# Expert 0's gate and up weight split and expert 1's weight loads moved into the routing stage, and the first residual tiles of the combine stage prefetched during the experts stage

A Trainium2 kernel in raw Bass, reviewed for correctness before it was run.

## The reference

~~~python
import math
import jax, jax.numpy as jnp
from jax import lax
import numpy as np
D_MODEL = 1024
BATCH = 1
SEQ = 1024
DEPTH = 1
DEC_BATCH = 8
DEC_SEQ = 4
PAST_LEN = 2048
PAGE_SIZE = 128
HEAD_DIM = 64
ATTN_HEADS = D_MODEL // HEAD_DIM
KV_HEADS = ATTN_HEADS // 4
GQA_GROUP = ATTN_HEADS // KV_HEADS
WINDOW = 128
N_BUCKETS = 32
MAX_DISTANCE = 128
RET_HEADS = 4
RET_DV = D_MODEL // RET_HEADS
RET_DK = RET_DV // 2
RET_CHUNK = 128
ROPE_BASE = 10000.0
IN_WIDTH = (ATTN_HEADS + 2 * KV_HEADS) * HEAD_DIM + RET_HEADS * (2 * RET_DK + 2 * RET_DV) + 2 * D_MODEL
N_GROUPS = 4
EXPERTS_PER_GROUP = 8
N_EXPERTS = N_GROUPS * EXPERTS_PER_GROUP
TOP_K = 2
EXPERT_FF = D_MODEL // 2
MOE_BLOCK = 128
NORM_EPS = 1e-6
NEG_INF = -1e30
kernel_name = 'hybrid_swa_sink_retention_hmoe_step'
def rms_norm(x, gain):
    x32 = x.astype(jnp.float32)
    y = x32 * lax.rsqrt(jnp.mean(x32 * x32, axis=-1, keepdims=True) + NORM_EPS)
    return (y * gain.astype(jnp.float32)).astype(x.dtype)
def t5_causal_bucket(dist):
    max_exact = N_BUCKETS // 2
    d_f = jnp.maximum(dist, 1).astype(jnp.float32)
    large = max_exact + (jnp.log(d_f / max_exact) / math.log(MAX_DISTANCE / max_exact)
                         * (N_BUCKETS - max_exact)).astype(jnp.int32)
    large = jnp.minimum(large, N_BUCKETS - 1)
    return jnp.where(dist < max_exact, dist, large)
def banded_sink_attention(q, k, v, k_hist, v_hist, hist_valid, sink, rel_bias):
    B, L = q.shape[:2]
    lq = min(WINDOW, L)
    nb = L // lq
    lk = WINDOW + lq
    qb = q.reshape(B, nb, lq, KV_HEADS, GQA_GROUP, HEAD_DIM)
    kb = k.reshape(B, nb, lq, KV_HEADS, HEAD_DIM)
    vb = v.reshape(B, nb, lq, KV_HEADS, HEAD_DIM)
    if nb == 1:
        k_prev, v_prev = k_hist[:, None], v_hist[:, None]
    else:
        k_prev = jnp.concatenate([k_hist[:, None], kb[:, :-1]], axis=1)
        v_prev = jnp.concatenate([v_hist[:, None], vb[:, :-1]], axis=1)
    k_ctx = jnp.concatenate([k_prev, kb], axis=2)
    v_ctx = jnp.concatenate([v_prev, vb], axis=2)
    prev_ok = (jnp.arange(nb) > 0) | hist_valid
    key_ok = jnp.concatenate([jnp.broadcast_to(prev_ok[:, None], (nb, WINDOW)),
                              jnp.ones((nb, lq), dtype=bool)], axis=1)
    dist = jnp.arange(lq)[:, None] + WINDOW - jnp.arange(lk)[None, :]
    band = (dist >= 0) & (dist < WINDOW)
    bias = rel_bias.astype(jnp.float32)[t5_causal_bucket(jnp.clip(dist, 0, WINDOW - 1))]
    bias = jnp.transpose(bias, (2, 0, 1)).reshape(KV_HEADS, GQA_GROUP, lq, lk)
    sink32 = sink.astype(jnp.float32).reshape(KV_HEADS, GQA_GROUP)[None, :, :, None, None]
    scale = HEAD_DIM ** -0.5
    def block(args):
        qn, kn, vn, ok = args
        s = jnp.einsum('bqhgd,bkhd->bhgqk', qn, kn).astype(jnp.float32) * scale + bias
        s = jnp.where(band & ok[None, :], s, NEG_INF)
        m = jnp.maximum(jnp.max(s, axis=-1, keepdims=True), sink32)
        p = jnp.exp(s - m)
        p = p / (jnp.sum(p, axis=-1, keepdims=True) + jnp.exp(sink32 - m))
        return jnp.einsum('bhgqk,bkhd->bqhgd', p.astype(vn.dtype), vn)
    out = lax.map(block, (jnp.moveaxis(qb, 1, 0), jnp.moveaxis(k_ctx, 1, 0),
                          jnp.moveaxis(v_ctx, 1, 0), key_ok))
    return jnp.moveaxis(out, 0, 1).reshape(B, L, ATTN_HEADS * HEAD_DIM)
def rotary(x, pos):
    half = x.shape[-1] // 2
    inv = ROPE_BASE ** (-jnp.arange(half, dtype=jnp.float32) * 2.0 / x.shape[-1])
    ang = pos.astype(jnp.float32)[:, None] * inv[None, :]
    cos = jnp.cos(ang)[None, :, None, :]
    sin = jnp.sin(ang)[None, :, None, :]
    x1, x2 = x[..., :half], x[..., half:]
    return jnp.concatenate([x1 * cos - x2 * sin, x2 * cos + x1 * sin], axis=-1)
def chunkwise_retention(q, k, v, s0):
    B, L, H, dk = q.shape
    dv = v.shape[-1]
    C = min(RET_CHUNK, L)
    nc = L // C
    log_gamma = jnp.log(1.0 - 2.0 ** (-5.0 - jnp.arange(H, dtype=jnp.float32)))
    idx = jnp.arange(C, dtype=jnp.float32)
    diff = idx[:, None] - idx[None, :]
    decay_in = jnp.where((diff >= 0)[..., None],
                         jnp.exp(jnp.maximum(diff, 0.0)[..., None] * log_gamma), 0.0)
    q_dec = jnp.exp((idx + 1.0)[:, None] * log_gamma)
    k_dec = jnp.exp((C - 1.0 - idx)[:, None] * log_gamma)
    c_dec = jnp.exp(C * log_gamma)
    qc = q.reshape(B, nc, C, H, dk)
    kc = k.reshape(B, nc, C, H, dk)
    vc = v.reshape(B, nc, C, H, dv)
    scores = jnp.einsum('bnihd,bnjhd->bnhij', qc, kc) * jnp.transpose(decay_in, (2, 0, 1))
    o_inner = jnp.einsum('bnhij,bnjhe->bnihe', scores, vc)
    def step(S, blk):
        qn, kn, vn = blk
        cross = jnp.einsum('bihd,bhde->bihe', qn * q_dec[None, :, :, None], S)
        S = S * c_dec[None, :, None, None] + jnp.einsum('bjhd,bjhe->bhde', kn * k_dec[None, :, :, None], vn)
        return S, cross
    s_final, cross = lax.scan(step, s0, (jnp.moveaxis(qc, 1, 0), jnp.moveaxis(kc, 1, 0), jnp.moveaxis(vc, 1, 0)))
    o = o_inner + jnp.moveaxis(cross, 0, 1)
    return o.reshape(B, L, H, dv), s_final
def retention_branch(q, k, v, g, s0, pos0):
    B, L = q.shape[:2]
    pos = pos0 + jnp.arange(L)
    q = rotary(q.reshape(B, L, RET_HEADS, RET_DK).astype(jnp.float32), pos)
    k = rotary(k.reshape(B, L, RET_HEADS, RET_DK).astype(jnp.float32), pos) * RET_DK ** -0.5
    v = v.reshape(B, L, RET_HEADS, RET_DV).astype(jnp.float32)
    o, s_new = chunkwise_retention(q, k, v, s0.astype(jnp.float32))
    o = o * lax.rsqrt(jnp.mean(o * o, axis=-1, keepdims=True) + NORM_EPS)
    o = o.reshape(B, L, RET_HEADS * RET_DV).astype(g.dtype) * jax.nn.silu(g)
    return o, s_new.astype(s0.dtype)
def parallel_mixer(xn, k_hist, v_hist, hist_valid, s0, pos0, w_in, attn_sink, rel_bias,
                   w_branch_attn, w_branch_ret, w_out):
    B, L, _ = xn.shape
    widths = [ATTN_HEADS * HEAD_DIM, KV_HEADS * HEAD_DIM, KV_HEADS * HEAD_DIM,
              RET_HEADS * RET_DK, RET_HEADS * RET_DK, RET_HEADS * RET_DV, RET_HEADS * RET_DV,
              D_MODEL, D_MODEL]
    cuts = np.cumsum(widths)[:-1].tolist()
    q_a, k_a, v_a, q_r, k_r, v_r, g_r, gate_a, gate_r = jnp.split(xn @ w_in, cuts, axis=-1)
    q_a = q_a.reshape(B, L, KV_HEADS, GQA_GROUP, HEAD_DIM)
    k_a = k_a.reshape(B, L, KV_HEADS, HEAD_DIM)
    v_a = v_a.reshape(B, L, KV_HEADS, HEAD_DIM)
    attn = banded_sink_attention(q_a, k_a, v_a, k_hist, v_hist, hist_valid, attn_sink, rel_bias)
    ret, s_new = retention_branch(q_r, k_r, v_r, g_r, s0, pos0)
    merged = jax.nn.sigmoid(gate_a) * (attn @ w_branch_attn) + jax.nn.sigmoid(gate_r) * (ret @ w_branch_ret)
    new_k = jnp.concatenate([k_hist, k_a], axis=1)[:, -WINDOW:]
    new_v = jnp.concatenate([v_hist, v_a], axis=1)[:, -WINDOW:]
    return merged @ w_out, new_k, new_v, s_new
def grouped_expert_mlp(xf, experts, gates, w_gate, w_up, w_down):
    T, D = xf.shape
    A = experts.size
    flat_e = experts.reshape(-1)
    flat_g = gates.reshape(-1)
    order = jnp.argsort(flat_e)
    sorted_e = flat_e[order]
    counts = jnp.bincount(flat_e, length=N_EXPERTS)
    padded = (counts + MOE_BLOCK - 1) // MOE_BLOCK * MOE_BLOCK
    pad_end = jnp.cumsum(padded)
    pad_start = pad_end - padded
    grp_start = jnp.cumsum(counts) - counts
    dest = pad_start[sorted_e] + jnp.arange(A) - grp_start[sorted_e]
    n_blocks = -(-A // MOE_BLOCK) + N_EXPERTS
    slot_tok = jnp.full((n_blocks * MOE_BLOCK,), T, jnp.int32).at[dest].set((order // TOP_K).astype(jnp.int32))
    slot_gate = jnp.zeros((n_blocks * MOE_BLOCK,), jnp.float32).at[dest].set(flat_g[order])
    block_expert = jnp.minimum(jnp.searchsorted(pad_end, jnp.arange(n_blocks) * MOE_BLOCK, side='right'),
                               N_EXPERTS - 1)
    x_pad = jnp.concatenate([xf, jnp.zeros((1, D), xf.dtype)], axis=0)
    def run_block(args):
        tok, e = args
        xb = x_pad[tok]
        hb = jax.nn.silu(xb @ w_gate[e]) * (xb @ w_up[e])
        return hb @ w_down[e]
    yb = lax.map(run_block, (slot_tok.reshape(n_blocks, MOE_BLOCK), block_expert))
    y = jnp.zeros((T + 1, D), jnp.float32).at[slot_tok].add(yb.reshape(-1, D).astype(jnp.float32) * slot_gate[:, None])
    return y[:T].astype(xf.dtype)
def hierarchical_moe(xn, w_router_group, b_router_group, w_router_expert, b_router_expert, w_gate, w_up, w_down):
    B, L, D = xn.shape
    xf = xn.reshape(B * L, D)
    x32 = xf.astype(jnp.float32)
    p_group = jax.nn.softmax(x32 @ w_router_group.astype(jnp.float32) + b_router_group.astype(jnp.float32), axis=-1)
    g_idx = jnp.argmax(p_group, axis=-1).astype(jnp.int32)
    g_w = jnp.max(p_group, axis=-1)
    fine = (x32 @ w_router_expert.astype(jnp.float32) + b_router_expert.astype(jnp.float32))
    fine = fine.reshape(B * L, N_GROUPS, EXPERTS_PER_GROUP)
    fine = jnp.einsum('tge,tg->te', fine, jax.nn.one_hot(g_idx, N_GROUPS, dtype=jnp.float32))
    top_p, top_i = lax.top_k(jax.nn.softmax(fine, axis=-1), TOP_K)
    gates = g_w[:, None] * top_p / jnp.sum(top_p, axis=-1, keepdims=True)
    experts = g_idx[:, None] * EXPERTS_PER_GROUP + top_i.astype(jnp.int32)
    y = grouped_expert_mlp(xf, experts, gates, w_gate, w_up, w_down)
    return y.reshape(B, L, D)
def decoder_layer(x, k_hist, v_hist, hist_valid, s0, pos0, norm_mix, w_in, attn_sink, rel_bias,
                  w_branch_attn, w_branch_ret, w_out, norm_ffn, w_router_group, b_router_group,
                  w_router_expert, b_router_expert, w_gate, w_up, w_down):
    h, new_k, new_v, s_new = parallel_mixer(rms_norm(x, norm_mix), k_hist, v_hist, hist_valid, s0, pos0,
                                            w_in, attn_sink, rel_bias, w_branch_attn, w_branch_ret, w_out)
    x = x + h
    x = x + hierarchical_moe(rms_norm(x, norm_ffn), w_router_group, b_router_group,
                             w_router_expert, b_router_expert, w_gate, w_up, w_down)
    return x, new_k, new_v, s_new
def setup_inputs(seed: int = 0) -> dict:
    key = jax.random.key(seed)
    ks = jax.random.split(key, 24)
    def nrm(k, shape, scale):
        return jax.random.normal(k, shape, jnp.float32) * scale
    attn_w = ATTN_HEADS * HEAD_DIM
    ret_w = RET_HEADS * RET_DV
    return {
        'x_prompt': nrm(ks[0], (BATCH, SEQ, D_MODEL), 1.0),
        'x_sample': nrm(ks[1], (DEC_BATCH, DEC_SEQ, D_MODEL), 1.0),
        'cache_k': nrm(ks[2], (DEPTH, DEC_BATCH, WINDOW, KV_HEADS, HEAD_DIM), 1.0),
        'cache_v': nrm(ks[3], (DEPTH, DEC_BATCH, WINDOW, KV_HEADS, HEAD_DIM), 1.0),
        'state_ret': nrm(ks[4], (DEPTH, DEC_BATCH, RET_HEADS, RET_DK, RET_DV), 0.3),
        'norm_mix': 1.0 + nrm(ks[5], (DEPTH, D_MODEL), 0.02),
        'w_in': nrm(ks[6], (DEPTH, D_MODEL, IN_WIDTH), D_MODEL ** -0.5),
        'attn_sink': nrm(ks[7], (DEPTH, ATTN_HEADS), 0.5),
        'rel_bias': nrm(ks[8], (N_BUCKETS, ATTN_HEADS), 0.5),
        'w_branch_attn': nrm(ks[9], (DEPTH, attn_w, D_MODEL), attn_w ** -0.5),
        'w_branch_ret': nrm(ks[10], (DEPTH, ret_w, D_MODEL), ret_w ** -0.5),
        'w_out': nrm(ks[11], (DEPTH, D_MODEL, D_MODEL), D_MODEL ** -0.5),
        'norm_ffn': 1.0 + nrm(ks[12], (DEPTH, D_MODEL), 0.02),
        'w_router_group': nrm(ks[13], (DEPTH, D_MODEL, N_GROUPS), D_MODEL ** -0.5),
        'b_router_group': nrm(ks[14], (DEPTH, N_GROUPS), 0.01),
        'w_router_expert': nrm(ks[15], (DEPTH, D_MODEL, N_EXPERTS), D_MODEL ** -0.5),
        'b_router_expert': nrm(ks[16], (DEPTH, N_EXPERTS), 0.01),
        'w_gate': nrm(ks[17], (DEPTH, N_EXPERTS, D_MODEL, EXPERT_FF), D_MODEL ** -0.5),
        'w_up': nrm(ks[18], (DEPTH, N_EXPERTS, D_MODEL, EXPERT_FF), D_MODEL ** -0.5),
        'w_down': nrm(ks[19], (DEPTH, N_EXPERTS, EXPERT_FF, D_MODEL), EXPERT_FF ** -0.5),
        'norm_final': 1.0 + nrm(ks[20], (D_MODEL,), 0.02),
    }
def reference(x_prompt, x_sample, cache_k, cache_v, state_ret, norm_mix, w_in, attn_sink, rel_bias,
              w_branch_attn, w_branch_ret, w_out, norm_ffn, w_router_group, b_router_group,
              w_router_expert, b_router_expert, w_gate, w_up, w_down, norm_final):
    yp, ys = x_prompt, x_sample
    bp = x_prompt.shape[0]
    pk, pv, ps, sk, sv, ss = [], [], [], [], [], []
    for layer in range(DEPTH):
        weights = (norm_mix[layer], w_in[layer], attn_sink[layer], rel_bias, w_branch_attn[layer],
                   w_branch_ret[layer], w_out[layer], norm_ffn[layer], w_router_group[layer],
                   b_router_group[layer], w_router_expert[layer], b_router_expert[layer],
                   w_gate[layer], w_up[layer], w_down[layer])
        hist0 = jnp.zeros((bp, WINDOW, KV_HEADS, HEAD_DIM), x_prompt.dtype)
        s_zero = jnp.zeros((bp, RET_HEADS, RET_DK, RET_DV), state_ret.dtype)
        yp, k1, v1, s1 = decoder_layer(yp, hist0, hist0, False, s_zero, 0, *weights)
        ys, k2, v2, s2 = decoder_layer(ys, cache_k[layer], cache_v[layer], True, state_ret[layer], PAST_LEN, *weights)
        pk.append(k1)
        pv.append(v1)
        ps.append(s1)
        sk.append(k2)
        sv.append(v2)
        ss.append(s2)
    return (rms_norm(yp, norm_final), rms_norm(ys, norm_final), jnp.stack(pk), jnp.stack(pv), jnp.stack(ps),
            jnp.stack(sk), jnp.stack(sv), jnp.stack(ss))
_drawn_inputs = setup_inputs
def setup_inputs(seed=0):
    import zlib
    import numpy as np
    out = dict(_drawn_inputs(seed))
    spreads = {}
    factors = {'attn_sink': 8.0, 'b_router_expert': 4.257, 'norm_final': 2.948}
    for name, (base, spread) in spreads.items():
        noise = np.random.default_rng([zlib.crc32(name.encode()), seed]).standard_normal(out[name].shape)
        drawn = base * np.exp(spread * noise) if base else spread * noise
        out[name] = __import__('jax').numpy.asarray(drawn.astype(out[name].dtype))
    for name, factor in factors.items():
        out[name] = (out[name] * factor).astype(out[name].dtype)
    return out
~~~

## The kernel before

This version passed the check below.

Parts that the change does not touch are left out, as marked.

~~~python
import math
from contextlib import ExitStack
import numpy as np
import concourse.bass as bass
from concourse import mybir
F32 = mybir.dt.float32
F32R = mybir.dt.float32r
I32 = mybir.dt.int32
U32 = mybir.dt.uint32
ACT = mybir.ActivationFunctionType
ALU = mybir.AluOpType
AX = mybir.AxisListType.X
ds = bass.ds
P = 128
D = 1024
KT = D // P
SEQ = 1024
NB = SEQ // P
DB, DL = 8, 4
NS = DB * DL
T = SEQ + NS
NT = NB + 1
TG = T // 3
HD = 64
KVH, GQA = 4, 4
HEADS = KVH * GQA
WINDOW = 128
BUCKETS = 32
SKEW = 3 * P
RH, DK, DV = 4, 128, 256
DVT = DV // P
PAST = 2048
EPS = 1e-6
NEG = -1e30
C_Q, C_K, C_V = 0, 1024, 1280
C_QR, C_KR, C_VR, C_GR, C_GA, C_GRT = 1536, 2048, 2560, 3584, 4608, 5632
NG, EPG = 4, 8
NE = NG * EPG
FF = 512
FT = FF // P
MAXBLK = T // P + 1
MAXOVER = 2 * T // P
SLOTS = (NE + MAXOVER) * P
ZW = 512
# ... lines 45 to 50 left out
def constants():
# ... lines 52 to 80 left out
    pos = np.concatenate([np.arange(SEQ), np.tile(PAST + np.arange(DL), DB), np.zeros(P - NS)]).astype(np.float32)
# ... lines 82 to 335 left out
def stage_attention(nc, ch):
# ... lines 337 to 348 left out
    Y_ROWS = (SLOTS - NE * P) // KVH
    S_PER = NB
    KEYS_AT = 6
    Z_PER, Z_OUT = 6, 5
    CHUNK = {1: (0, 0), 2: (0, 1), 4: (1, 0), 5: (1, 1), 6: (2, 0), 7: (2, 1)}
    ORDER = list(CHUNK)
    assert all(min((g + 1) * TG, SEQ) <= (n + 2) * P and (g < 2 or n >= 3) for n, (g, _) in CHUNK.items())
    projected = lambda c, k: 2 + len(CHUNK) * c + k
    with ExitStack() as st:
# ... lines 358 to 365 left out
        S = sb("a_S", [P, 2, GQA, 2 * P])
        PT = sb("a_PT", [P, 2, GQA, P])
# ... lines 368 to 371 left out
        ZT = sb("a_ZT", [P, 2, P])
        Z = sb("a_Z", [P, P + NS])
# ... lines 374 to 387 left out
        with nc.Block() as block:
# ... lines 389 to 506 left out
            def _(dve):
# ... lines 508 to 545 left out
                def body(c, last):
# ... lines 547 to 549 left out
                    def sampled(step):
# ... lines 551 to 554 left out
                        if step == 3:
# ... lines 556 to 560 left out
                            dve.wait_ge(z_nm, c + 1)
                            dve.tensor_tensor(zs[:, 2:3], zs[:, 0:1], ch.negsink_rows[:, ds(c, 1)], ALU.subtract).then_inc(z_d, 1)
                        if step == 5:
                            for par in range(2):
# ... lines 565 to 715 left out
def stage_branch_attn(nc, ch):
    sem = ch.sem
    KINDS = 3
# ... lines 719 to 722 left out
    with ExitStack() as st:
# ... lines 724 to 738 left out
        with nc.Block() as block:
            @block.sync
            def _(sp):
                def load(m, q):
                    src = (ch.w_in[:, :, ds(m * P + C_GA, P)], ch.w_in[:, :, ds(m * P + C_GRT, P)], ch.w_attn[:, :, ds(m * P, P)])[q]
                    sp.dma_start(raw[:, q], src).then_inc(w_in[q], 16)
# ... lines 745 to 763 left out
            def _(act):
                def split_hi(m, q):
                    act.wait_ge(w_in[q], m * 16 + 16)
                    act.activation(wH[:, q], raw[:, q], ACT.Copy).then_inc(hi_done, 1)
                split_hi(0, 0)
                split_hi(0, 1)
                for k in range(KT):
                    act.activation(brH[:, k, :], ch.attn[:, k, :], ACT.Copy).then_inc(a_hi, 1)
                split_hi(0, 2)
                def step(m, m2, last):
# ... lines 774 to 786 left out
            def _(dve):
                def split_lo(m, q):
                    dve.wait_ge(hi_done, m * KINDS + q + 1)
                    dve.tensor_tensor(wL[:, q], raw[:, q], wH[:, q].bitcast(F32), ALU.subtract).then_inc(lo_done, 1)
                split_lo(0, 0)
                split_lo(0, 1)
                for k in range(KT):
                    dve.wait_ge(a_hi, k + 1)
                    dve.tensor_tensor(brL[:, k, :], ch.attn[:, k, :], brH[:, k, :].bitcast(F32), ALU.subtract).then_inc(a_lo, 1)
                split_lo(0, 2)
                def step(m, m2, last):
# ... lines 798 to 821 left out
def stage_retention(nc, ch, ret):
    sem = ch.sem
    ORDER = [(C_GR, DV, 4), (C_GR + P, DV, 5), (C_QR, DK, 0), (C_KR, DK, 1), (C_VR, DV, 2), (C_VR + P, DV, 3)]
    PIECES = len(ORDER)
    CHUNKS = [(f, g) for f in range(DVT) for g in range(3)]
# ... lines 827 to 836 left out
    with ExitStack() as st:
# ... lines 838 to 852 left out
        S = sb("r_S", [P, DV])
# ... lines 854 to 870 left out
        with nc.Block() as block:
            @block.sync
            def _(sp):
                for dst, name in ((cos, "cos"), (sin, "sin"), (decay, "decay"), (sdecay, "samp_decay"), (qdec, "q_decay"), (kdec, "k_decay"),
                                  (sqdec, "samp_q_decay"), (cdec, "c_decay"), (scdec, "samp_c_decay"), (skdec, "samp_k_decay"), (ones, "ones")):
                    sp.dma_start(dst[:], ch.c[name]).then_inc(tab_in, 16)
                def load(h, p):
                    c0, step, _ = ORDER[p % PIECES]
                    sp.wait_ge(lo_done, h * PIECES + p - 1)
# ... lines 880 to 930 left out
            def _(act):
                def split_hi(h, p, count):
                    slot = ORDER[p][2]
                    act.wait_ge(w_in[p % 2], count)
                    act.activation(wH[:, :, slot * P:(slot + 1) * P], raw[:, p % 2], ACT.Copy).then_inc(hi_done, 1)
                def sigmoid(bank, f, g):
                    return act.activation(gs[:, f, g * TG:(g + 1) * TG], bank[:, 0:TG], ACT.Sigmoid)
                def body(h, last):
# ... lines 939 to 945 left out
                    def evac_v(t):
# ... lines 947 to 951 left out
                        else:
                            act.wait_ge(o_mm, h * NT)
                            act.wait_ge(z_mm, h * DB)
                        act.activation(v[0:m, t % 3], banks[t % 2][0:m, 2 * P:4 * P], ACT.Copy).then_inc(v_out, 1)
                    evac_v(0)
                    evac_v(1)
                    for t in range(NT):
                        m = rows_of(t)
                        act.wait_ge(turned, h * NT + t + 1)
                        act.activation(qkT[:, :, 0:m], banks[2][:, 0:3 * P].rearrange("p (a i) -> p a i", a=3)[:, :, 0:m], ACT.Copy).then_inc(t_out, 1)
                        if t + 2 < NT:
                            evac_v(t + 2)
# ... lines 964 to 990 left out
            def _(dve):
                def split_lo(h, p):
                    slot = ORDER[p][2]
                    cols = slice(slot * P, (slot + 1) * P)
                    dve.wait_ge(hi_done, h * PIECES + p + 1)
                    dve.tensor_tensor(wL[:, :, cols], raw[:, p % 2], wH[:, :, cols].bitcast(F32), ALU.subtract).then_inc(lo_done, 1)
                def silu(bank, f, g):
                    cols = slice(g * TG, (g + 1) * TG)
# ... lines 999 to 1187 left out
def stage_merge(nc, ch, ret):
# ... lines 1189 to 1192 left out
    with ExitStack() as st:
# ... lines 1194 to 1205 left out
        with nc.Block() as block:
# ... lines 1207 to 1217 left out
            def _(pool):
                def load(m, s):
                    pool.dma_start(gate[:, s], ch.gate_t[:, ds(m, 1), :].rearrange("p o t -> p (o t)")).then_inc(g_in[s], 16)
                    pool.dma_start(m1[:, s], ch.m1_t[:, ds(m, 1), :].rearrange("p o t -> p (o t)")).then_inc(m_in[s], 16)
# ... lines 1222 to 1229 left out
            def _(act):
                def step(j, s, last):
                    m = j * 2 + s
                    if not last:
                        act.wait_ge(w_in[s], j * 16 + 32)
                        act.wait_ge(mm_done, m + 1)
                        act.activation(wH[:, s], raw[:, s], ACT.Copy).then_inc(hi_done, 1)
                    act.wait_ge(sum_done, m + 1)
                    act.activation(ch.xH[:, ds(m, 1), :], gate[:, s:s + 1], ACT.Copy).then_inc(mh_done, 1)
                act.wait_ge(w_in[0], 16)
                act.activation(wH[:, 0], raw[:, 0], ACT.Copy).then_inc(hi_done, 1)
                for k in range(KT):
                    act.activation(rH[:, k, :], ret[:, k, :], ACT.Copy).then_inc(r_hi, 1)
                act.wait_ge(w_in[1], 16)
                act.activation(wH[:, 1], raw[:, 1], ACT.Copy).then_inc(hi_done, 1)
                walk(act, step)
            @block.vector
            def _(dve):
                def split_lo(s, count):
                    dve.wait_ge(hi_done, count)
                    dve.tensor_tensor(wL[:, s], raw[:, s], wH[:, s].bitcast(F32), ALU.subtract).then_inc(lo_done, 1)
                def step(j, s, last):
                    m = j * 2 + s
# ... lines 1253 to 1263 left out
                    dve.wait_ge(mh_done, m + 1)
                    dve.tensor_tensor(ch.xL[:, ds(m, 1), :], gate[:, s:s + 1], ch.xH[:, ds(m, 1), :].bitcast(F32), ALU.subtract).then_inc(ml_done, 1)
                split_lo(0, 1)
                for k in range(KT):
                    dve.wait_ge(r_hi, k + 1)
                    dve.tensor_tensor(rL[:, k, :], ret[:, k, :], rH[:, k, :].bitcast(F32), ALU.subtract).then_inc(r_lo, 1)
                split_lo(1, 2)
                walk(dve, step)
# ... lines 1272 to 1283 left out
def stage_out(nc, ch):
# ... lines 1285 to 1290 left out
    NH = D // 512
    with ExitStack() as st:
# ... lines 1293 to 1301 left out
        with nc.Block() as block:
# ... lines 1303 to 1314 left out
            def _(pool):
# ... lines 1316 to 1318 left out
                for t in range(NT):
                    m, s = rows_of(t), t % 2
                    pool.wait_ge(add_done, t + 1)
                    pool.dma_start(ch.x2_d[t * P:t * P + m, :], x2[0:m, s]).then_inc(x2_st[s], 16)
                    pool.wait_ge(xn_done, t + 1)
                    pool.dma_start(ch.xn2_d[t * P:t * P + m, :], xn[0:m, s]).then_inc(xn_st[s], 16)
# ... lines 1325 to 1329 left out
            def _(act):
                for q in range(KT):
                    act.wait_ge(w_in[q % 2], 16 * (q // 2 + 1))
                    act.activation(wH[:, :, q * P:(q + 1) * P], raw[:, q % 2], ACT.Copy).then_inc(hi_done, 1)
                def front(t):
                    m, s = rows_of(t), t % 2
                    act.wait_ge(add_done, t + 1)
                    act.activation(junk[0:m], x2[0:m, s], ACT.Square, accum_out=stat[0:m, s, 0:1]).then_inc(sq_done, 1)
                    act.wait_ge(ms_done, t + 1)
                    act.activation(stat[0:m, s, 2:3], stat[0:m, s, 1:2], ACT.Sqrt).then_inc(root_done, 1)
                def back(t):
                    m = rows_of(t)
                    act.wait_ge(turned, t * 2 + 1)
                    act.wait_ge(r_mm, t)
                    act.activation(xT[:, 0:4, 0:m], banks[4][:].rearrange("p (k i) -> p k i", k=4)[:, :, 0:m], ACT.Copy).then_inc(t_out0, 1)
                for t in range(NT + 1):
                    if t < NT:
# ... lines 1347 to 1350 left out
            def _(dve):
                dve.memset(ch.logits[:], 0.0).then_inc(r_out, 1)
                for q in range(KT):
                    dve.wait_ge(hi_done, q + 1)
                    cols = slice(q * P, (q + 1) * P)
                    dve.tensor_tensor(wL[:, :, cols], raw[:, q % 2], wH[:, :, cols].bitcast(F32), ALU.subtract).then_inc(lo_done, 1)
                dve.wait_ge(tab_in, 16 * 5)
                def front(t):
# ... lines 1359 to 1433 left out
def stage_route(nc, ch):
    sem = ch.sem
    step, tab_in, e_done, c_mm, scat, zeroed = sem("t_step"), sem("t_tab"), sem("t_exp"), sem("t_mm"), sem("t_scat"), sem("t_zero")
    with ExitStack() as st:
# ... lines 1438 to 1451 left out
        thr, cmp = sb("t_thr", [P, MAXBLK - 1]), sb("t_cmp", [P, NE, MAXOVER])
        slotp, slotf = sb("t_slotp", [P, NT, 2, NE]), sb("t_slotf", [P, NT, 2])
        tabf = sb("t_tabf", [P, 1 + MAXOVER])
        banks = ch.banks
        def across(ap, n):
            return ap.rearrange("p (a o) -> p a o", o=1).broadcast_to([P, ap.shape[1], n])
        with nc.Block() as block:
            @block.sync
            def _(sp):
                for dst, name in ((iota, "iota"), (before, "before"), (ones, "ones"), (tokens, "tokens"), (noexp, "no_expert")):
                    sp.dma_start(dst[:], ch.c[name]).then_inc(tab_in, 16)
                sp.dma_start(ch.toktab.rearrange("(b p) o -> b (p o)", p=P), ch.c["zero_slots"]).then_inc(zeroed, 16)
                for kind in "gud":
                    for q in range(NQ):
                        expert_chunk(sp, ch, kind, 0, q)
            @block.scalar
            def _(act):
                act.wait_ge(step, ch.route_steps["group"])
                act.activation(eg[:], eg[:], ACT.Exp).then_inc(e_done, 1)
                act.wait_ge(step, ch.route_steps["pair"])
                act.activation(e2[:], e2[:], ACT.Exp).then_inc(e_done, 1)
            @block.vector
            def _(dve):
                count = [0]
                def done(ins):
                    ins.then_inc(step, 1)
                    count[0] += 1
                    dve.wait_ge(step, count[0])
                dve.wait_ge(tab_in, 16 * 5)
                LG = ch.logits
                done(dve.memset(g8[:], -3e38))
                done(dve.tensor_copy(g8[:, :, 0:NG], LG[:, :, 0:NG]))
                for t in range(NT):
                    done(dve.max(gm8[:, t, :], g8[:, t, :]))
                    done(dve.max_index(gi8[:, t, :], gm8[:, t, :], g8[:, t, :]))
                done(dve.tensor_tensor(eg[:], LG[:, :, 0:NG], gm8[:, :, 0:1].broadcast_to([P, NT, NG]), ALU.subtract))
                assert count[0] == ch.route_steps["group"]
# ... lines 1489 to 1533 left out
                done(dve.tensor_tensor(over[:], over[:], delta[:, None, :].broadcast_to([P, NT, NE]), ALU.mult))
                done(dve.tensor_tensor(slotv[:], slotv[:], over[:], ALU.add))
                done(dve.tensor_scalar(delta[:], iota[:, 0:NE], float(P), None, ALU.mult))
                done(dve.tensor_tensor(slotv[:], slotv[:], delta[:, None, :].broadcast_to([P, NT, NE]), ALU.add))
                for k in range(2):
                    done(dve.tensor_tensor(slotp[:, :, k, :], hot[:, :, k, :], slotv[:], ALU.mult))
                done(dve.tensor_reduce(slotf[:], slotp[:], AX, ALU.add))
                done(dve.tensor_copy(ch.slots[:], slotf[:]))
                assert count[0] == ch.route_steps["slots"]
                done(dve.tensor_copy(tabf[:, 0:1], scan[:, a, NE - 1:NE]))
                done(dve.tensor_tensor(cmp[:].rearrange("p e j -> p (e j)").rearrange("p (j e) -> p j e", e=NE),
                                       scan[:, a:a + 1, :].broadcast_to([P, MAXOVER, NE]), across(iota[:, 0:MAXOVER], NE), ALU.is_le))
                done(dve.tensor_reduce(tabf[:, 1:], cmp[:].rearrange("p e j -> p (e j)").rearrange("p (j e) -> p j e", e=NE), AX, ALU.add))
                done(dve.tensor_scalar(tabf[:, 1:], tabf[:, 1:], float(NE - 1), None, ALU.min))
                done(dve.tensor_copy(ch.beyond[:], tabf[0:1, :]))
            @block.tensor
            def _(pe):
                pe.wait_ge(tab_in, 16 * 5)
                pe.wait_ge(step, ch.route_steps["hot"])
                flat = both[:].rearrange("p t e -> p (t e)")
                pe.matmul(banks[0][:, 0:NT * NE], before[:], flat, start=True, stop=True)
                pe.matmul(banks[1][:, 0:NT * NE], ones[:], flat, start=True, stop=True).then_inc(c_mm, 1)
            @block.gpsimd
            def _(pool):
                pool.wait_ge(tab_in, 16 * 5)
                pool.wait_ge(zeroed, 16)
                pool.wait_ge(step, ch.route_steps["slots"])
                for t in range(NT):
                    m = rows_of(t)
                    for k in range(2):
                        pool.indirect_dma_start(out=ch.toktab, out_offset=bass.IndirectOffsetOnAxis(ap=ch.slots[0:m, t, k:k + 1], axis=0),
                                                in_=tokens[0:m, t:t + 1], in_offset=None).then_inc(scat, 16)
                pool.wait_ge(scat, 16 * 2 * NT)
NQ = 4
def expert_chunk(sp, ch, kind, e, q):
    w = {"g": ch.w_gate, "u": ch.w_up, "d": ch.w_down}[kind][ds(e, 1)].rearrange("o (k p) n -> p (o k) n", p=P)
    dst = ch.e_raw[kind][:, q]
    if kind == "d":
        sp.dma_start(dst, w[:, q, :]).then_inc(ch.e_w_in[kind][q], 16)
    else:
        sp.dma_start(dst.rearrange("p (k n) -> p k n", k=2), w[:, 2 * q:2 * q + 2, :]).then_inc(ch.e_w_in[kind][q], 16)
def stage_experts(nc, ch):
    sem = ch.sem
    w_in = ch.e_w_in
    w_hi, w_lo, used = ({kind: sem(f"e_{n}{kind}") for kind in "gud"} for n in ("hi", "lo", "use"))
    idx_in, rows_in, x_turned, x_hi, x_lo = sem("e_idx"), sem("e_rows"), sem("e_xt"), sem("e_xhi"), sem("e_xlo")
    sig, mul, h_done, h_turned, h_hi, h_lo, y_a, y_b, y_st, go = (
        sem("e_sig"), sem("e_mul"), sem("e_h"), sem("e_ht"), sem("e_hhi"), sem("e_hlo"), sem("e_ya"), sem("e_yb"), sem("e_yst"), sem("e_go"))
    with ExitStack() as st:
        sb = ch.sbuf(st)
        raw = ch.e_raw
        H = {k: sb(f"e_H{k}", [P, NQ, 1024], F32R) for k in "gud"}
        L = {k: sb(f"e_L{k}", [P, NQ, 1024], F32R) for k in "gud"}
        idx = sb("e_idxs", [P, 1], I32)
        rows = sb("e_rowss", [P, D])
        xH, xL = sb("e_xH", [P, KT, P], F32R), sb("e_xL", [P, KT, P], F32R)
        hH, hL = sb("e_hH", [P, FT, P], F32R), sb("e_hL", [P, FT, P], F32R)
        sg, h = sb("e_sg", [P, FF]), sb("e_hs", [P, FF])
        y = sb("e_y", [P, D])
        banks = ch.banks
        XT, G, U, HT, Y = banks[0:2], banks[2], banks[3], banks[4], banks[5:7]
        def walk(eng, body):
            body(0, True, 2)
            with eng.Fori(1, NE - 2) as e:
                body(e, False, 2)
            body(NE - 2, False, 1)
            body(NE - 1, False, 0)
        with nc.Block() as block:
            @block.sync
            def _(sp):
                def load(kind, e):
                    for q in range(NQ):
                        sp.wait_ge(w_lo[kind], (e - 1) * NQ + q + 1)
                        expert_chunk(sp, ch, kind, e, q)
                def body(e, first, left):
                    if not first:
                        load("d", e)
                    if left >= 2:
                        load("g", e + 2)
                        load("u", e + 2)
                for kind in "gu":
                    load(kind, 1)
                walk(sp, body)
            @block.gpsimd
            def _(pool):
                def gather(e):
                    pool.wait_ge(x_turned, e * 2)
                    apart(pool, ch)
                    pool.dma_start(idx[:], ch.toktab[ds(e * P, P), :]).then_inc(idx_in, 16)
                    pool.wait_ge(idx_in, e * 16 + 16)
                    apart(pool, ch)
                    pool.indirect_dma_start(out=rows[:], out_offset=None, in_=ch.xn2_d,
                                            in_offset=bass.IndirectOffsetOnAxis(ap=idx[:, 0:1], axis=0)).then_inc(rows_in, 16)
                def body(e, first, left):
                    if left >= 1:
                        gather(e + 1)
                pool.memset(idx[:], 0).then_inc(go, 1)
                pool.wait_ge(go, 1)
                gather(0)
# ... lines 1633 to 1635 left out
            def _(act):
                def split_hi(kind, e):
                    for q in range(NQ):
                        act.wait_ge(w_in[kind][q], e * 16 + 16)
                        act.wait_ge(used[kind], e * NQ + q + 1)
                        act.activation(H[kind][:, q], raw[kind][:, q], ACT.Copy).then_inc(w_hi[kind], 1)
                def rows_hi(e):
                    for b in range(2):
                        act.wait_ge(x_turned, e * 2 + b + 1)
                        act.activation(xH[:, 4 * b:4 * b + 4].rearrange("p k i -> p (k i)"), XT[b][:], ACT.Copy).then_inc(x_hi, 1)
                def hidden_hi(e):
                    act.wait_ge(h_turned, e + 1)
                    act.activation(hH[:].rearrange("p k i -> p (k i)"), HT[:], ACT.Copy).then_inc(h_hi, 1)
                def gate_sigmoid(e):
                    act.wait_ge(used["g"], e * NQ + 2 * NQ)
                    act.wait_ge(h_done, e)
                    act.activation(sg[:], G[:], ACT.Sigmoid).then_inc(sig, 1)
                def out_evac(e):
                    act.wait_ge(used["d"], e * NQ + 2 * NQ)
                    act.wait_ge(y_st, e * 16)
                    act.activation(y[:, 0:512], Y[0][:], ACT.Copy).then_inc(y_a, 1)
                    act.wait_ge(y_a, e + 1)
                    act.wait_ge(y_b, e + 1)
                    apart(act, ch)
                    act.dma_start(ch.y_d[ds(e * P, P), :], y[:]).then_inc(y_st, 16)
                def body(e, first, left):
                    if not first:
                        split_hi("d", e - 1)
                        hidden_hi(e - 1)
                    if left >= 1:
                        split_hi("g", e + 1)
                        rows_hi(e + 1)
                    gate_sigmoid(e)
                    if left >= 1:
                        split_hi("u", e + 1)
                    if not first:
                        out_evac(e - 1)
                split_hi("g", 0)
                rows_hi(0)
                split_hi("u", 0)
                walk(act, body)
                split_hi("d", NE - 1)
                hidden_hi(NE - 1)
                out_evac(NE - 1)
            @block.vector
            def _(dve):
                def split_lo(kind, e):
                    for q in range(NQ):
                        dve.wait_ge(w_hi[kind], e * NQ + q + 1)
                        dve.tensor_tensor(L[kind][:, q], raw[kind][:, q], H[kind][:, q].bitcast(F32), ALU.subtract).then_inc(w_lo[kind], 1)
                def rows_lo(e):
                    for b in range(2):
                        dve.wait_ge(x_hi, e * 2 + b + 1)
                        cols = slice(4 * b, 4 * b + 4)
                        dve.tensor_tensor(xL[:, cols].rearrange("p k i -> p (k i)"), XT[b][:], xH[:, cols].rearrange("p k i -> p (k i)").bitcast(F32),
                                          ALU.subtract).then_inc(x_lo, 1)
                def hidden_lo(e):
                    dve.wait_ge(h_hi, e + 1)
                    dve.tensor_tensor(hL[:].rearrange("p k i -> p (k i)"), HT[:], hH[:].rearrange("p k i -> p (k i)").bitcast(F32),
                                      ALU.subtract).then_inc(h_lo, 1)
                def hidden(e):
                    dve.wait_ge(sig, e + 1)
                    dve.wait_ge(h_turned, e)
                    dve.tensor_tensor(h[:], G[:], sg[:], ALU.mult).then_inc(mul, 1)
                    dve.wait_ge(mul, e + 1)
                    dve.wait_ge(used["u"], e * NQ + 2 * NQ)
                    dve.tensor_tensor(h[:], U[:], h[:], ALU.mult).then_inc(h_done, 1)
                def out_evac(e):
                    dve.wait_ge(used["d"], e * NQ + 2 * NQ)
                    dve.wait_ge(y_st, e * 16)
                    dve.tensor_copy(y[:, 512:1024], Y[1][:]).then_inc(y_b, 1)
                def body(e, first, left):
                    if not first:
                        split_lo("d", e - 1)
                        hidden_lo(e - 1)
                    if left >= 1:
                        split_lo("g", e + 1)
                        rows_lo(e + 1)
                    hidden(e)
                    if left >= 1:
                        split_lo("u", e + 1)
                    if not first:
                        out_evac(e - 1)
                split_lo("g", 0)
                rows_lo(0)
                split_lo("u", 0)
                walk(dve, body)
                split_lo("d", NE - 1)
                hidden_lo(NE - 1)
                out_evac(NE - 1)
            @block.tensor
            def _(pe):
                def product(kind, out, e):
                    for q in range(NQ):
                        pe.wait_ge(w_lo[kind], e * NQ + q + 1)
                        for k2 in range(2):
                            k, cols = 2 * q + k2, slice(k2 * 512, (k2 + 1) * 512)
                            mm = split_matmuls(pe, out[:], (xH[:, k, :], xL[:, k, :]), (H[kind][:, q, cols], L[kind][:, q, cols]), k == 0, k == KT - 1)
                        mm.then_inc(used[kind], 1)
                def down(e):
                    pe.wait_ge(h_lo, e + 1)
                    pe.wait_ge(y_a, e)
                    pe.wait_ge(y_b, e)
                    for q in range(NQ):
                        pe.wait_ge(w_lo["d"], e * NQ + q + 1)
                        for f in range(2):
                            cols = slice(f * 512, (f + 1) * 512)
                            mm = split_matmuls(pe, Y[f][:], (hH[:, q, :], hL[:, q, :]), (H["d"][:, q, cols], L["d"][:, q, cols]), q == 0, q == NQ - 1)
                        mm.then_inc(used["d"], 1)
                def turn_rows(e):
                    pe.wait_ge(rows_in, e * 16 + 16)
# ... lines 1747 to 1774 left out
def stage_beyond(nc, ch):
# ... lines 1776 to 1778 left out
    with ExitStack() as st:
# ... lines 1780 to 1792 left out
        with nc.Block() as block:
# ... lines 1794 to 1819 left out
            def _(act):
                def body(j):
# ... lines 1822 to 1827 left out
                    act.wait_ge(h_turned, j + 1)
                    act.activation(hT[:].rearrange("p k i -> p (k i)"), banks[4][:], ACT.Copy).then_inc(h_out, 1)
                    act.wait_ge(d_mm, j + 1)
                    act.wait_ge(y_st, j * 16)
# ... lines 1832 to 1854 left out
                            mm = pe.matmul(bank[:], xT[:, k, :], w[:, k, :], start=(k == 0), stop=(k == KT - 1))
                        mm.then_inc(done, 1)
                    pe.wait_ge(h_done, j + 1)
                    for k in range(FT):
                        tr = pe.transpose(banks[4][:, k * P:(k + 1) * P], h[:, k * P:(k + 1) * P], ch.ident[:])
                    tr.then_inc(h_turned, 1)
                    pe.wait_ge(h_out, j + 1)
                    pe.wait_ge(y_out, j)
                    for f in range(2):
                        for k in range(FT):
                            mm = pe.matmul(banks[5 + f][:], hT[:, k, :], wd[:, k, f * 512:(f + 1) * 512], start=(k == 0), stop=(k == FT - 1))
                    mm.then_inc(d_mm, 1)
                each(pe, body)
def stage_combine(nc, ch):
    sem = ch.sem
    AHEAD = 4
    g_in, y_in, x_in, m_done, a_done, sq_done, ms_done, root_done, rstd_done, o_done, o_st = (
        sem("c_gain"), [sem(f"c_y{s}") for s in range(AHEAD)], [sem(f"c_x{s}") for s in range(AHEAD)], sem("c_m"), sem("c_a"), sem("c_sq"), sem("c_ms"), sem("c_root"),
        sem("c_rstd"), sem("c_o"), [sem("c_st0"), sem("c_st1")])
    with ExitStack() as st:
        sb = ch.sbuf(st)
        Y, x2, o = sb("c_Y", [P, AHEAD, 2, D]), sb("c_x2s", [P, AHEAD, D]), sb("c_os", [P, 2, D])
        junk, gain, stat = sb("c_junk", [P, D]), sb("c_gains", [P, D]), sb("c_stat", [P, 2, 4])
        with nc.Block() as block:
            @block.sync
            def _(sp):
                sp.dma_start(gain[:], ch.norm_final.broadcast_to([P, D])).then_inc(g_in, 16)
                for t in range(NT):
                    m, s = rows_of(t), t % AHEAD
                    if t >= AHEAD:
                        sp.wait_ge(m_done, t - AHEAD + 1)
                    sp.dma_start(x2[0:m, s], ch.x2_d[t * P:t * P + m, :]).then_inc(x_in[s], 16)
            @block.gpsimd
            def _(pool):
                for t in range(NT):
                    m, s = rows_of(t), t % AHEAD
                    if t >= AHEAD:
                        pool.wait_ge(o_done, t - AHEAD + 1)
                    for k in range(2):
                        pool.indirect_dma_start(out=Y[0:m, s, k, :], out_offset=None, in_=ch.y_d,
                                                in_offset=bass.IndirectOffsetOnAxis(ap=ch.slots[0:m, t, k:k + 1], axis=0)).then_inc(y_in[s], 16)
            @block.scalar
            def _(act):
                def store(t):
                    m, s = rows_of(t), t % 2
                    act.wait_ge(o_done, t + 1)
                    dst = ch.y_sample if t == NB else ch.y_prompt[t * P:(t + 1) * P, :]
                    act.dma_start(dst, o[0:m, s]).then_inc(o_st[s], 16)
                for t in range(NT):
                    m, s = rows_of(t), t % 2
                    act.wait_ge(a_done, t + 1)
                    act.activation(junk[0:m], Y[0:m, t % AHEAD, 0], ACT.Square, accum_out=stat[0:m, s, 0:1]).then_inc(sq_done, 1)
                    act.wait_ge(ms_done, t + 1)
                    act.activation(stat[0:m, s, 2:3], stat[0:m, s, 1:2], ACT.Sqrt).then_inc(root_done, 1)
# ... lines 1909 to 1912 left out
            def _(dve):
                dve.wait_ge(g_in, 16)
                for t in range(NT):
                    m, s = rows_of(t), t % 2
                    a = t % AHEAD
                    dve.wait_ge(y_in[a], 32 * (t // AHEAD + 1))
                    dve.wait_ge(x_in[a], 16 * (t // AHEAD + 1))
                    y0, y1 = Y[0:m, a, 0], Y[0:m, a, 1]
                    dve.scalar_tensor_tensor(out=y0, in0=y0, scalar=ch.gates[0:m, t, 0:1], in1=x2[0:m, a], op0=ALU.mult, op1=ALU.add).then_inc(m_done, 1)
                    dve.wait_ge(m_done, t + 1)
                    dve.scalar_tensor_tensor(out=y0, in0=y1, scalar=ch.gates[0:m, t, 1:2], in1=y0, op0=ALU.mult, op1=ALU.add).then_inc(a_done, 1)
                    dve.wait_ge(sq_done, t + 1)
# ... lines 1925 to 1932 left out
CONSTS = ("ident", "skew_hot", "skew_mask", "samp_hot", "samp_mask", "sink_hot", "cos", "sin", "decay", "samp_decay", "q_decay", "k_decay",
          "samp_q_decay", "samp_k_decay", "c_decay", "samp_c_decay", "ones", "before", "iota", "tokens", "no_expert", "zero_slots")
INPUTS = ("x_prompt", "x_sample", "cache_k", "cache_v", "state_ret", "norm_mix", "w_in", "attn_sink", "rel_bias", "w_branch_attn",
          "w_branch_ret", "w_out", "norm_ffn", "w_router_group", "b_router_group", "w_router_expert", "b_router_expert", "w_gate",
          "w_up", "w_down", "norm_final")
OUTPUTS = (("y_prompt", (1, SEQ, D)), ("y_sample", (DB, DL, D)), ("new_k_prompt", (1, 1, WINDOW, KVH, HD)), ("new_v_prompt", (1, 1, WINDOW, KVH, HD)),
           ("new_state_prompt", (1, 1, RH, DK, DV)), ("new_k_sample", (1, DB, WINDOW, KVH, HD)), ("new_v_sample", (1, DB, WINDOW, KVH, HD)),
           ("new_state_sample", (1, DB, RH, DK, DV)))
def hybrid_decoder_layer(nc, ins, outs, consts, stages=99):
# ... lines 1942 to 1965 left out
    skew = nc.dram_tensor("skew", [HEADS, P * SKEW], F32).ap()
    ch.skew = skew
    ch.skew_read = bass.AP(skew.tensor, P - 1, [[SKEW - 1, P], [P * SKEW, HEADS], [1, 2 * P]])
    ch.gate_t = nc.dram_tensor("gate_t", [P, KT, T], F32).ap()
    ch.m1_t = nc.dram_tensor("m1_t", [P, KT, T], F32).ap()
    ch.x2_d = nc.dram_tensor("x2_d", [T, D], F32).ap()
    ch.xn2_d = nc.dram_tensor("xn2_d", [T, D], F32).ap()
    ch.toktab = nc.dram_tensor("toktab", [SLOTS, 1], I32).ap()
    ch.y_d = nc.dram_tensor("y_d", [SLOTS, D], F32).ap()
    with ExitStack() as top:
        ch.sem = lambda name: nc.alloc_semaphore(name=name)
        ch.sbuf = lambda st: (lambda name, shape, dt=F32: st.enter_context(nc.sbuf_tensor(name, shape, dt)))
# ... lines 1978 to 1980 left out
        def mixer_sem(name):
            mixer_sems.append(nc.alloc_semaphore(name=name))
            return mixer_sems[-1]
        ch.sem = mixer_sem
        ch.banks = [top.enter_context(nc.psum_tensor(f"bank{i}", [P, 512], F32)) for i in range(8)]
# ... lines 1986 to 2014 left out
                return ch
            with ExitStack() as rs:
                ret = ch.sbuf(rs)("ret", [P, KT, T])
                stage_retention(nc, ch, ret)
                if stages < 6:
                    return ch
            stage_merge(nc, ch, ret)
            if stages < 7:
                return ch
            stage_out(nc, ch)
        if stages < 8:
            return ch
        nc.clear_and_free_semaphores(mixer_sems)
        nc.all_engine_barrier()
        ch.sem = lambda name: nc.alloc_semaphore(name=name)
        with ExitStack() as es:
            sb = ch.sbuf(es)
            ch.e_raw = {kind: sb(f"e_raw{kind}", [P, NQ, 1024]) for kind in "gud"}
            ch.e_w_in = {kind: [ch.sem(f"e_w{kind}{q}") for q in range(NQ)] for kind in "gud"}
            stage_route(nc, ch)
            if stages < 9:
                return ch
            stage_experts(nc, ch)
        stage_beyond(nc, ch)
        stage_combine(nc, ch)
    return ch
def kernel(**inputs):
    import concourse.bacc as bacc
    from concourse.bass_utils import run_bass_kernel_spmd
    nc = bacc.Bacc("TRN2", target_bir_lowering=False, num_devices=1)
    arrays, ins, outs, consts = {}, {}, {}, {}
    for name in INPUTS:
        a = np.ascontiguousarray(inputs[name])
        arrays[f"in_{name}"] = a
        ins[name] = nc.dram_tensor(f"in_{name}", a.shape, mybir.dt.from_np(a.dtype), kind="ExternalInput").ap()
    for name, a in constants().items():
        a = np.ascontiguousarray(a)
        arrays[f"const_{name}"] = a
        consts[name] = nc.dram_tensor(f"const_{name}", a.shape, mybir.dt.from_np(a.dtype), kind="ExternalInput").ap()
    for name, shape in OUTPUTS:
        outs[name] = nc.dram_tensor(f"out_{name}", shape, F32, kind="ExternalOutput").ap()
# ... lines 2056 to 2059 left out
~~~

## The change

While routing runs, the scalar, vector and sync engines have time to prepare the first expert. The change splits expert 0's gate and up weights into high and low float32r parts there, and requests expert 1's raw gate and up chunks as soon as their buffers are free. The split tensors and their semaphores therefore move up to the scope shared by routing and experts. The first four residual tiles of the combine stage are also loaded at the end of the experts stage, into a buffer that outlives it, so that combine starts with them on chip.

~~~diff
--- before.py
+++ after.py
@@ -1463,14 +1463,22 @@
                 sp.dma_start(ch.toktab.rearrange("(b p) o -> b (p o)", p=P), ch.c["zero_slots"]).then_inc(zeroed, 16)
                 for kind in "gud":
                     for q in range(NQ):
                         expert_chunk(sp, ch, kind, 0, q)
+                for kind in "gu":
+                    for q in range(NQ):
+                        sp.wait_ge(ch.e_w_lo[kind], q + 1)
+                        expert_chunk(sp, ch, kind, 1, q)
             @block.scalar
             def _(act):
                 act.wait_ge(step, ch.route_steps["group"])
                 act.activation(eg[:], eg[:], ACT.Exp).then_inc(e_done, 1)
                 act.wait_ge(step, ch.route_steps["pair"])
                 act.activation(e2[:], e2[:], ACT.Exp).then_inc(e_done, 1)
+                for kind in "gu":
+                    for q in range(NQ):
+                        act.wait_ge(ch.e_w_in[kind][q], 16)
+                        act.activation(ch.e_H[kind][:, q], ch.e_raw[kind][:, q], ACT.Copy).then_inc(ch.e_w_hi[kind], 1)
             @block.vector
             def _(dve):
                 count = [0]
                 def done(ins):
@@ -1545,8 +1553,12 @@
                                        scan[:, a:a + 1, :].broadcast_to([P, MAXOVER, NE]), across(iota[:, 0:MAXOVER], NE), ALU.is_le))
                 done(dve.tensor_reduce(tabf[:, 1:], cmp[:].rearrange("p e j -> p (e j)").rearrange("p (j e) -> p j e", e=NE), AX, ALU.add))
                 done(dve.tensor_scalar(tabf[:, 1:], tabf[:, 1:], float(NE - 1), None, ALU.min))
                 done(dve.tensor_copy(ch.beyond[:], tabf[0:1, :]))
+                for kind in "gu":
+                    for q in range(NQ):
+                        dve.wait_ge(ch.e_w_hi[kind], q + 1)
+                        dve.tensor_tensor(ch.e_L[kind][:, q], ch.e_raw[kind][:, q], ch.e_H[kind][:, q].bitcast(F32), ALU.subtract).then_inc(ch.e_w_lo[kind], 1)
             @block.tensor
             def _(pe):
                 pe.wait_ge(tab_in, 16 * 5)
                 pe.wait_ge(step, ch.route_steps["hot"])
@@ -1563,8 +1575,9 @@
                     for k in range(2):
                         pool.indirect_dma_start(out=ch.toktab, out_offset=bass.IndirectOffsetOnAxis(ap=ch.slots[0:m, t, k:k + 1], axis=0),
                                                 in_=tokens[0:m, t:t + 1], in_offset=None).then_inc(scat, 16)
                 pool.wait_ge(scat, 16 * 2 * NT)
+AHEAD = 4
 NQ = 4
 def expert_chunk(sp, ch, kind, e, q):
     w = {"g": ch.w_gate, "u": ch.w_up, "d": ch.w_down}[kind][ds(e, 1)].rearrange("o (k p) n -> p (o k) n", p=P)
     dst = ch.e_raw[kind][:, q]
@@ -1574,17 +1587,15 @@
         sp.dma_start(dst.rearrange("p (k n) -> p k n", k=2), w[:, 2 * q:2 * q + 2, :]).then_inc(ch.e_w_in[kind][q], 16)
 def stage_experts(nc, ch):
     sem = ch.sem
     w_in = ch.e_w_in
-    w_hi, w_lo, used = ({kind: sem(f"e_{n}{kind}") for kind in "gud"} for n in ("hi", "lo", "use"))
+    w_hi, w_lo, used = ch.e_w_hi, ch.e_w_lo, {kind: sem(f"e_use{kind}") for kind in "gud"}
     idx_in, rows_in, x_turned, x_hi, x_lo = sem("e_idx"), sem("e_rows"), sem("e_xt"), sem("e_xhi"), sem("e_xlo")
     sig, mul, h_done, h_turned, h_hi, h_lo, y_a, y_b, y_st, go = (
         sem("e_sig"), sem("e_mul"), sem("e_h"), sem("e_ht"), sem("e_hhi"), sem("e_hlo"), sem("e_ya"), sem("e_yb"), sem("e_yst"), sem("e_go"))
     with ExitStack() as st:
         sb = ch.sbuf(st)
-        raw = ch.e_raw
-        H = {k: sb(f"e_H{k}", [P, NQ, 1024], F32R) for k in "gud"}
-        L = {k: sb(f"e_L{k}", [P, NQ, 1024], F32R) for k in "gud"}
+        raw, H, L = ch.e_raw, ch.e_H, ch.e_L
         idx = sb("e_idxs", [P, 1], I32)
         rows = sb("e_rowss", [P, D])
         xH, xL = sb("e_xH", [P, KT, P], F32R), sb("e_xL", [P, KT, P], F32R)
         hH, hL = sb("e_hH", [P, FT, P], F32R), sb("e_hL", [P, FT, P], F32R)
@@ -1610,11 +1621,11 @@
                         load("d", e)
                     if left >= 2:
                         load("g", e + 2)
                         load("u", e + 2)
-                for kind in "gu":
-                    load(kind, 1)
                 walk(sp, body)
+                for t in range(AHEAD):
+                    sp.dma_start(ch.x2_tiles[:, t], ch.x2_d[t * P:(t + 1) * P, :]).then_inc(ch.x2_in[t], 16)
             @block.gpsimd
             def _(pool):
                 def gather(e):
                     pool.wait_ge(x_turned, e * 2)
@@ -1669,11 +1680,9 @@
                     if left >= 1:
                         split_hi("u", e + 1)
                     if not first:
                         out_evac(e - 1)
-                split_hi("g", 0)
                 rows_hi(0)
-                split_hi("u", 0)
                 walk(act, body)
                 split_hi("d", NE - 1)
                 hidden_hi(NE - 1)
                 out_evac(NE - 1)
@@ -1715,11 +1724,9 @@
                     if left >= 1:
                         split_lo("u", e + 1)
                     if not first:
                         out_evac(e - 1)
-                split_lo("g", 0)
                 rows_lo(0)
-                split_lo("u", 0)
                 walk(dve, body)
                 split_lo("d", NE - 1)
                 hidden_lo(NE - 1)
                 out_evac(NE - 1)
@@ -1866,24 +1873,22 @@
                     mm.then_inc(d_mm, 1)
                 each(pe, body)
 def stage_combine(nc, ch):
     sem = ch.sem
-    AHEAD = 4
     g_in, y_in, x_in, m_done, a_done, sq_done, ms_done, root_done, rstd_done, o_done, o_st = (
-        sem("c_gain"), [sem(f"c_y{s}") for s in range(AHEAD)], [sem(f"c_x{s}") for s in range(AHEAD)], sem("c_m"), sem("c_a"), sem("c_sq"), sem("c_ms"), sem("c_root"),
+        sem("c_gain"), [sem(f"c_y{s}") for s in range(AHEAD)], ch.x2_in, sem("c_m"), sem("c_a"), sem("c_sq"), sem("c_ms"), sem("c_root"),
         sem("c_rstd"), sem("c_o"), [sem("c_st0"), sem("c_st1")])
     with ExitStack() as st:
         sb = ch.sbuf(st)
-        Y, x2, o = sb("c_Y", [P, AHEAD, 2, D]), sb("c_x2s", [P, AHEAD, D]), sb("c_os", [P, 2, D])
+        Y, x2, o = sb("c_Y", [P, AHEAD, 2, D]), ch.x2_tiles, sb("c_os", [P, 2, D])
         junk, gain, stat = sb("c_junk", [P, D]), sb("c_gains", [P, D]), sb("c_stat", [P, 2, 4])
         with nc.Block() as block:
             @block.sync
             def _(sp):
                 sp.dma_start(gain[:], ch.norm_final.broadcast_to([P, D])).then_inc(g_in, 16)
-                for t in range(NT):
+                for t in range(AHEAD, NT):
                     m, s = rows_of(t), t % AHEAD
-                    if t >= AHEAD:
-                        sp.wait_ge(m_done, t - AHEAD + 1)
+                    sp.wait_ge(m_done, t - AHEAD + 1)
                     sp.dma_start(x2[0:m, s], ch.x2_d[t * P:t * P + m, :]).then_inc(x_in[s], 16)
             @block.gpsimd
             def _(pool):
                 for t in range(NT):
@@ -2026,11 +2031,14 @@
             return ch
         nc.clear_and_free_semaphores(mixer_sems)
         nc.all_engine_barrier()
         ch.sem = lambda name: nc.alloc_semaphore(name=name)
+        ch.x2_tiles, ch.x2_in = ch.sbuf(top)("x2_tiles", [P, AHEAD, D]), [ch.sem(f"c_x{s}") for s in range(AHEAD)]
         with ExitStack() as es:
             sb = ch.sbuf(es)
             ch.e_raw = {kind: sb(f"e_raw{kind}", [P, NQ, 1024]) for kind in "gud"}
+            ch.e_H, ch.e_L = ({kind: sb(f"e_{part}{kind}", [P, NQ, 1024], F32R) for kind in "gud"} for part in "HL")
+            ch.e_w_hi, ch.e_w_lo = ({kind: ch.sem(f"e_{part}{kind}") for kind in "gud"} for part in ("hi", "lo"))
             ch.e_w_in = {kind: [ch.sem(f"e_w{kind}{q}") for q in range(NQ)] for kind in "gud"}
             stage_route(nc, ch)
             if stages < 9:
                 return ch
~~~

## The check

The check is the build for the chip, then a run in the instruction-level simulator with its race detector on. The run must end, and the outputs must be finite and agree with the reference within bounds. The ways it can end:

A. it passes
B. a data race: two accesses to the same memory (SBUF, PSUM or DRAM) that nothing orders, a PSUM bank conflict among them
C. a semaphore race: a wait that different increments can meet, or an increment or clear that is not ordered with a wait and can change what the wait sees
D. deadlock or hang: instructions wait on each other for ever, whether the build finds the cycle, the simulator stops, or the run times out
E. NaN or inf turns up in an output or on the way
F. wrong values: finite, but they differ from the reference by more than the check allows
G. a read of memory that was never written or still holds another tile's data, or an access out of bounds
H. the build refuses the kernel: no space, an operand or instruction that the hardware rules do not allow, or a check of the builder such as low-precision accumulation
I. the chip stops the program with an error

## The review, before the run

**Raw chunk reuse in routing (`e_raw`).** SP overwrites chunk q with expert 1 only after `sp.wait_ge(ch.e_w_lo[kind], q + 1)`. DVE raises that semaphore on the subtract that reads raw. The subtract waited for `e_w_hi`, which ACT raised on its own read of raw. Both readers are therefore finished before the DMA is issued. The old `load(kind, 1)` waited for (1-1)*4+q+1, the same value.

**`e_w_in` counts.** Each g or u chunk semaphore gets 16 for expert 0 and reaches 32 for expert 1. ACT waits for 16 in routing, and the second DMA cannot start until that wait has passed. In experts, `split_hi("g", 1)` waits for 1*16+16 = 32. The d chunks are still loaded once in routing and first split in `body(1)` at 16. By the Trainium skill page "DMA: Bandwidth & Descriptors", only the full count shows that data has landed, and every wait here is a multiple of 16 with one DMA in flight per semaphore.

**`w_hi` and `w_lo` counts.** Routing leaves both at 4 for g and u, and at 0 for d. In experts, `split_lo("g", 1)` waits for 5 to 8, `product` for expert 0 waits for 1 to 4, and `load("g", 2)` waits for 5 to 8. All of these continue correctly. The prologue splits were removed from ACT and DVE together, so nothing is counted twice.

**`used`.** This is the place that deserves the least trust, because the initial increment is in omitted code. The waits imply a start value of NQ: expert 0 used to wait for q+1, and `gate_sigmoid(0)` waits for 8. SP, ACT and DVE are shown in full without it, so it most likely sits in the tensor program, ahead of the products. The first g and u waits are now NQ+q+1, which only expert 0's products can satisfy. The old wait protected freshly allocated H buffers, which need no protection at first use in routing.

**Cycles.** In routing, ACT finishes both Exps before it splits, so DVE's softmax steps never wait on the weights. DVE subtracts last, and SP waits only on DVE. In experts, the gather leads to `turn_rows(0)`, `rows_hi(0)`, `rows_lo(0)`, the product and then `split_hi("g", 1)`. No edge points back. Product g must already wait for `x_lo` itself, since in every body `split_lo("g")` precedes `rows_lo`.

**Residual tiles.** SP loads slots 0 to 3 after `walk`, raising each `x2_in[t]` to 16. Combine waits for 16*(t//4+1). Tile 4 goes to slot 0 after `m_done` reaches 1 and raises its semaphore to 32; tile 8 with 32 rows raises it to 48. The loop `range(AHEAD, NT)` neither repeats nor omits a tile. `x2_d` was completed in the mixer, before the semaphore clear and `all_engine_barrier()`. Later stages write `y_d`, not `x2_d`. `x2_tiles` belongs to `top`, so closing `es` does not free it under a DMA.

**Space.** raw, H and L take 48 KiB each, 144 KiB together, and `x2_tiles` adds 16. Experts adds rows 4, xH/xL 8, hH/hL 4, sg/h 4 and y 4, which makes about 184 KiB plus small persistent tables. Routing's tables are small, at most about 2.3 KiB each. The skill page "SBUF — State Buffer" gives about 208 KiB usable per partition, so both fit. Combine is no larger than before.

**Address reuse.** Experts' small tiles now lie over routing's tiles. Routing waits for its table loads and for all 18 scatters. The earlier H/L allocation relied on the same block boundary.

**Names, shapes, numerics.** `AHEAD` is now at module level, and tensor and semaphore names stay unique. Split instructions, dtypes and operand shapes are identical, with aligned start partitions. PSUM use is unchanged, and so are the values computed.

Chances: A 88%, B 3%, C 3%, D 2%, E 0.5%, F 1%, G 0.5%, H 1.5%, I 0.5%.

Forecast: A

## The result

The version passed the check.

## Which parts matter

Each of these was run through the same check:

- the change without its part at lines 1578 to 1617 (from `w_hi, w_lo, used = ({kind: sem(f"e_{n}{kind}") for kind in "gud"} for `) of the kernel before: was refused by the build ("AssertionError: semaphore name "e_hig" already allocated /   line 2047, in hybrid_decoder_layer: stage_experts(nc, ch) /   line 1591, in stage_experts: w_hi, w_lo, used = ({kind: sem(f"e_{n}{kind}") for kind in "gud"} for n in ("hi", "lo", "use"))")
- the change without its part at lines 1870 to 1876 (from `AHEAD = 4`) of the kernel before: was refused by the build ("AssertionError: semaphore name "c_x0" already allocated /   line 2065, in kernel: hybrid_decoder_layer(nc, ins, outs, consts) /   line 2048, in hybrid_decoder_layer: stage_combine(nc, ch)")

## Why

The version passed, so the task is to show what keeps the moved work ordered. Three places carry the risk.

**Raw buffers used twice inside routing.** SP, in program order, first loads expert 0's chunks and then expert 1's gate and up chunks into the same `e_raw` slots. Between the two stands `sp.wait_ge(ch.e_w_lo[kind], q + 1)`. DVE raises that semaphore on its subtract, which is the last reader of the raw chunk. That subtract follows `dve.wait_ge(ch.e_w_hi[kind], q + 1)`, which ACT raises on its own read of the same chunk. One wait therefore covers both readers. Had SP waited on `e_w_hi` instead, DVE could still be reading raw when the new DMA arrived, which would be a race (not run).

**Counts carried across the stage boundary.** Routing leaves `e_w_hi` and `e_w_lo` at 4 for gate and up, and at 0 for down.
- In experts, the split for expert 1 waits for `e * NQ + q + 1` with e = 1, that is 5 to 8.
- `product` for expert 0 waits for 1 to 4.
- The load semaphore `e_w_in` stands at 16 for expert 0 and reaches 32 with expert 1, matching `e * 16 + 16`.

These numbers fit because the change removes the prologue calls `split_hi("g", 0)`, `split_hi("u", 0)`, their `split_lo` partners and `load(kind, 1)` together. Leaving `load(kind, 1)` in place would load expert 1 twice and put the load counts 16 too high from then on (not run).

The high and low parts are protected by `used`. ACT writes expert 1 into `H` chunk q only after `act.wait_ge(used[kind], e * NQ + q + 1)`. The old expert 0 waits and `gate_sigmoid(0)`, which waits for 8, imply a starting value of 4. The increment itself is in lines left out. With that start, only expert 0's product on chunk q can satisfy ACT's wait. DVE's write of `L` follows through `w_hi`.

**Residual tiles.** SP fills slots 0 to 3 after `walk`, bringing each `x2_in` to 16. Combine's SP loop now runs over `range(AHEAD, NT)`, that is tiles 4 to 8, each behind `sp.wait_ge(m_done, t - AHEAD + 1)`. Slot 0 receives tiles 0, 4 and 8, so its semaphore reaches 16, 32 and 48. DVE waits for `16 * (t // AHEAD + 1)`, the same three values. The buffer comes from `ch.sbuf(top)`, so it stays allocated when `es` closes and while `stage_beyond` runs. Had it been allocated in `es`, its space could have been given to later tensors under the data (not run).

**No cycle.** In routing, ACT runs both `Exp` activations ahead of its weight splits, and DVE runs its whole chain of `done` steps ahead of its subtracts. A late weight load thus holds up neither side's routing work.

**Space.** `e_raw`, `e_H` and `e_L` take 48 KiB per partition each. With 16 KiB for `x2_tiles` and 24 KiB for the experts' own tiles, the sum is 184 KiB plus small tables. The build accepted it.

**What the part-removal runs decide.** Both were refused at build for a semaphore name already allocated, `e_hig` and `c_x0`. They show that moving the allocations and reusing them must go together. They never reached the simulator, so they say nothing about the ordering of the moved loads and splits. The evidence rests there on the single pass. Whether the change is faster is not shown.

## On a chip

No run on a chip is shown, so execution and speed there remain open. The printed code waits for full multiples of 16 on the weight and residual loads and keeps one of these loads in flight per semaphore, which is what the Trainium skill page "DMA: Bandwidth & Descriptors" asks for before data counts as landed.

## The review in hindsight

The forecast was right. The deciding step was to treat the counts as continuing across the stage boundary: "Routing leaves both at 4 for g and u, and at 0 for d", followed by checking each later wait against that. Together with the observation that "Both readers are therefore finished before the DMA is issued", this closed the two likeliest faults, a double count and an overwrite of a raw chunk still being read.

The review also handled the missing increment of `used` well. It derived a start of NQ from waits that were already there, such as `gate_sigmoid(0)` waiting for 8, and named this as the place deserving the least trust. The pass agrees with that value without displaying it. The residual-tile count was worked through to 48, the final value for slot 0, and the lifetime of `x2_tiles` was checked against `es`. No real flaw is visible.

## What to carry to other kernels

When a prologue moves into an earlier stage, write down the value each semaphore holds at the boundary and check the first wait after it. Check also that every engine's copy of the prologue was removed. When a buffer is refilled earlier than before, find every reader, on every engine, and confirm that the refill waits, directly or through another wait, on each of them. Move an allocation and all its uses together: both runs that left the old allocation in place were refused for a repeated semaphore name.
